# A change to a kernel

A Trainium2 kernel in raw Bass. Each change is traced through the code before it is run; then its result is given, and at the end why.

## The inputs

From the reference program:

~~~python
D_MODEL = 1024
BATCH = 1
SEQ = 256
DEPTH = 4
DEC_BATCH = 8
DEC_SEQ = 8
PAST_LEN = 2048
PAGE_SIZE = 128
N_MIXERS = 3
N_SGU_LAYERS = (DEPTH + 2) // 3
N_RET_LAYERS = (DEPTH + 1) // 3
N_GLA_LAYERS = DEPTH // 3
SGU_CHUNK = 128
SGU_WIDTH = D_MODEL
SGU_GROUPS = 4
RET_HEADS = 4
RET_DK = D_MODEL // RET_HEADS
RET_DV = 2 * D_MODEL // RET_HEADS
RET_CHUNK = 128
ROPE_BASE = 10000.0
GLA_HEADS = 4
GLA_DK = D_MODEL // 2 // GLA_HEADS
GLA_DV = D_MODEL // GLA_HEADS
GLA_GATE_RANK = 16
GLA_TAU = 16.0
GLA_CHUNK = 64
PEER_HEADS = 8
PEER_NKEYS = 128
PEER_EXPERTS = PEER_NKEYS * PEER_NKEYS
PEER_QDIM = 256
PEER_TOPK = 16
PEER_BLOCK = 256
DN_ALPHA = (2.0 * DEPTH) ** 0.25
DN_BETA = (8.0 * DEPTH) ** -0.25
LN_EPS = 1e-5
kernel_name = 'hybrid_sgu_retnet_gla_peer_step'
F32 = jnp.float32
~~~

The reference program's inputs, by name, type and shape:

~~~text
x_prompt: float32 [1, 256, 1024]
x_sample: float32 [8, 8, 1024]
state_ret: float32 [1, 8, 4, 256, 512]
state_gla: float32 [1, 8, 4, 128, 256]
sgu_w_in: float32 [2, 1024, 2048]
sgu_b_in: float32 [2, 2048]
sgu_v_g: float32 [2, 1024]
sgu_v_b: float32 [2, 1024]
sgu_w_s: float32 [2, 4, 128, 128]
sgu_b_s: float32 [2, 4, 128]
sgu_w_out: float32 [2, 1024, 1024]
ret_w_in: float32 [1, 1024, 6144]
ret_gn_g: float32 [1, 2048]
ret_w_out: float32 [1, 2048, 1024]
gla_w_in: float32 [1, 1024, 3088]
gla_w_a2: float32 [1, 16, 512]
gla_b_a: float32 [1, 512]
gla_rms_g: float32 [1, 256]
gla_w_out: float32 [1, 1024, 1024]
peer_w_q: float32 [4, 1024, 2048]
peer_keys_a: float32 [4, 128, 128]
peer_keys_b: float32 [4, 128, 128]
peer_u: float32 [4, 16384, 1024]
peer_v: float32 [4, 16384, 1024]
ln_g: float32 [4, 2, 1024]
ln_b: float32 [4, 2, 1024]
~~~

## The kernel

This version passes the check below. Parts that the changes do not touch are left out, as marked.

~~~python
from collections import namedtuple
from contextlib import ExitStack, contextmanager
import numpy as np
import concourse.bass as bass
from concourse import mybir
F32 = mybir.dt.float32
F16 = mybir.dt.float16
U32 = mybir.dt.uint32
ALU = mybir.AluOpType
ACT = mybir.ActivationFunctionType
AX = mybir.AxisListType.X
D = 1024
KT = D // 128
PROMPT, NB, LS = 256, 8, 8
SAMPLE = NB * LS
T = PROMPT + SAMPLE
ROWS = [128, 128, SAMPLE]
TILES = [(0, 128), (128, 128), (256, SAMPLE)]
DEPTH = 4
PAST = 2048
H = 4
EPS = 1e-5
ALPHA = (2.0 * DEPTH) ** 0.25
GROUP = 512
# ... lines 25 to 30 stand in the diff
LOWEST = -3.0e38
Job = namedtuple("Job", "col kind dest func bias scale width")
def ret_log_decay():
    return np.log1p(-np.exp2(-5.0 - np.arange(H))).astype(np.float32)
def shape_constants():
    f = np.float32
    def exp(x):
        return np.exp(x.astype(np.float64)).astype(f)
    pos = np.concatenate([np.arange(PROMPT), np.tile(PAST + np.arange(LS), NB)]).astype(f)
    inv = (10000.0 ** (-np.arange(0, 256, 2) / 256)).astype(f)
    ang = (pos[None, :] * inv[:, None]).astype(f)
    lg = ret_log_decay()
    step = np.concatenate([np.arange(128), np.arange(128), np.tile(np.arange(LS), NB)]).astype(f)
    size = np.concatenate([np.full(PROMPT, 128), np.full(SAMPLE, LS)]).astype(f)
    cross = exp((step + 1)[None, :] * lg[:, None])
    keep = exp((size - 1 - step)[None, :] * lg[:, None]) / f(16)
    rel = np.arange(128)[None, :] - np.arange(128)[:, None]
    decay = np.where(rel >= 0, exp(np.maximum(rel, 0).astype(f)[None] * lg[:, None, None]) / f(16), 0).astype(f)
# ... lines 49 to 62 left out
    rows = np.ones((128, 1), f)
    return {
        "c_cos": np.cos(ang.astype(np.float64)).astype(f),
        "c_sin": np.sin(ang.astype(np.float64)).astype(f),
        "c_cross": (rows[:, None] * cross[None]).astype(f),
# ... lines 68 to 72 left out
        "c_memcol": (rows[:, None] * member.T[None]).astype(f),
        "c_levels": np.ascontiguousarray(np.stack(levels).astype(f).transpose(1, 0, 2)),
        "c_start": (rows * start[None]).astype(f),
        "c_dec": (rows[:, None] * dec[None]).astype(f),
        "c_ident": np.eye(128, dtype=f),
        "c_iota": (rows * np.arange(NK)[None]).astype(f),
        "c_ones": np.ones((1, 128), f),
    }
def build(nc, io, out):
# ... lines 82 to 88 left out
    def linker(eng, sem):
        n = [0]
        def link(ins):
            n[0] += 1
            ins.then_inc(sem, 1)
            eng.wait_ge(sem, n[0])
# ... lines 95 to 98 left out
    ps = root.enter_context(nc.psum_tensor("ps", [128, 8, 512], F32))
# ... lines 100 to 121 left out
    def emit_transpose_copies(act, s, banks):
        n = 0
        for i, (t0, r) in enumerate(TILES):
            for q in range(KT // 4):
                act.wait_ge(s.tp, n + 1)
                nc.scalar.copy(x_T[:, 4 * q:4 * q + 4, t0:t0 + r],
# ... lines 128 to 130 left out
    def emit_high_parts(act, s):
        act.wait_ge(s.tp_used, 3 * KT // 4)
        for q in range(KT // 4):
            nc.scalar.copy(x_hi[:, 4 * q:4 * q + 4, :], x_T[:, 4 * q:4 * q + 4, :]).then_inc(s.hi, 1)
    def emit_low_parts(dve, s):
        for q in range(KT // 4):
            dve.wait_ge(s.hi, q + 1)
            nc.vector.tensor_tensor(x_lo[:, 4 * q:4 * q + 4, :], x_T[:, 4 * q:4 * q + 4, :],
                                    x_hi[:, 4 * q:4 * q + 4, :], ALU.subtract)
# ... lines 140 to 161 left out
    def project_in(w, jobs):
# ... lines 163 to 168 left out
        with ExitStack() as ctx, phase("w0", "w1", "w_hi", "w_lo", "out", "out_used") as (block, s):
# ... lines 170 to 183 left out
            def _(pe):
                for n, (g, j, f) in enumerate(units):
# ... lines 186 to 191 left out
                    parts = ((w_hi, x_hi), (w_hi, x_lo), (w_lo, x_hi))
                    if j.kind == "feature":
                        m = min(128, j.width - 128 * f)
                        for k in range(KT):
                            for e, (ww, xx) in enumerate(parts):
# ... lines 197 to 199 left out
                    else:
                        t0, r = TILES[f]
                        for k in range(KT):
                            for e, (ww, xx) in enumerate(parts):
# ... lines 204 to 211 left out
            def _(act):
                def split(g):
# ... lines 214 to 217 left out
                    for k in range(0, KT, KT // 2):
                        nc.scalar.activation(w_hi[:, g % 2, k:k + KT // 2, 0:j.width],
                                             w_in[:, g % 2, k:k + KT // 2, 0:j.width], ACT.Copy, scale=W_SCALE
                                             ).then_inc(s.w_hi, 1)
                split(0)
                for n, (g, j, f) in enumerate(units):
# ... lines 224 to 229 left out
                    nc.scalar.activation(dst, ps[0:dst.shape[0], n % 6, 0:width], j.func, bias=bias,
                                         scale=j.scale / W_SCALE).then_inc(s.out_used, 1)
            @block.vector
            def _(dve):
                for g, j in enumerate(jobs):
                    for k in range(0, KT, KT // 2):
                        dve.wait_ge(s.w_hi, 2 * g + k // (KT // 2) + 1)
                        at = (slice(None), g % 2, slice(k, k + KT // 2), slice(0, j.width))
                        nc.vector.scalar_tensor_tensor(out=w_lo[at], in0=w_in[at], scalar=W_SCALE, in1=w_hi[at],
                                                       op0=ALU.mult, op1=ALU.subtract).then_inc(s.w_lo, 1)
    def job(col, kind, dest, func=None, bias=None, scale=1.0, width=GROUP):
        return Job(col, kind, dest, func or ACT.Copy, bias, scale, width)
    def project_out(w, src, kt):
        with ExitStack() as ctx, phase("w0", "w1", "w2", "w3", "hi", "lo", "src_hi", "out") as (block, s):
# ... lines 244 to 250 left out
            def _(sp):
                for k in range(kt):
                    if k >= 4:
                        sp.wait_ge(s.lo, k - 3)
                    sp.dma_start(w_in[:, k % 4, :], w[128 * k:128 * k + 128, :]).then_inc(w_sem[k % 4], 16)
            @block.scalar
            def _(act):
                for k in range(kt):
                    nc.scalar.copy(s_hi[:, k, :], src[:, k, :]).then_inc(s.src_hi, 1)
# ... lines 260 to 262 left out
                    nc.scalar.activation(w_hi[:, k % 4, :], w_in[:, k % 4, :], ACT.Copy, scale=W_SCALE
                                         ).then_inc(s.hi, 1)
            @block.vector
            def _(dve):
                for k in range(kt):
                    dve.wait_ge(s.src_hi, k + 1)
                    nc.vector.tensor_tensor(s_lo[:, k, :], src[:, k, :], s_hi[:, k, :], ALU.subtract)
                    dve.wait_ge(s.hi, k + 1)
                    nc.vector.scalar_tensor_tensor(out=w_lo[:, k % 4, :], in0=w_in[:, k % 4, :], scalar=W_SCALE,
                                                   in1=w_hi[:, k % 4, :], op0=ALU.mult, op1=ALU.subtract
                                                   ).then_inc(s.lo, 1)
            @block.tensor
            def _(pe):
                for k in range(kt):
                    pe.wait_ge(s.lo, k + 1)
# ... lines 278 to 285 left out
    def residual_norm(layer, which):
        with ExitStack() as ctx, phase("loaded", "step", "var", "std", "affine", "gain", "ready",
# ... lines 288 to 301 left out
            def _(dve):
                link = linker(dve, s.step)
# ... lines 304 to 312 left out
                for i, (t0, r) in enumerate(TILES):
# ... lines 314 to 317 left out
                    link(nc.vector.tensor_scalar(x, x, mv[0:r, i, 0:1], rs[0:r, i:i + 1], ALU.subtract, ALU.mult))
# ... lines 319 to 339 left out
    def sgu(j, layer):
        w_in, w_out = io["sgu_w_in"][j], io["sgu_w_out"][j]
        with ExitStack() as ctx:
# ... lines 343 to 380 left out
            jobs = [job(GROUP * g, "feature", lambda f, g=g: u_T[:, 4 * g + f, :], ACT.Gelu_apprx_tanh,
                        b_col[:, 4 * g:4 * g + 4]) for g in range(2)]
            jobs += [job(D + GROUP * g, "token", lambda i, g=g: v[0:ROWS[i], i, GROUP * g:GROUP * g + GROUP],
                         ACT.Gelu_apprx_tanh, b_row[:, D + GROUP * g:D + GROUP * g + GROUP]) for g in range(2)]
            project_in(w_in, jobs)
            with phase("step", "var", "std", "gain", "ready", "mix", "mix_used", "stored") as (block, s):
# ... lines 387 to 391 left out
                def _(dve):
                    link = linker(dve, s.step)
# ... lines 394 to 398 left out
                    for i, (t0, r) in enumerate(TILES):
# ... lines 400 to 403 left out
                        link(nc.vector.tensor_scalar(row, row, mv[0:r, i, 0:1], rs[0:r, i:i + 1],
                                                     ALU.subtract, ALU.mult))
# ... lines 406 to 442 left out
    def recurrent(kd, width, chunks, att, qc, qm, kp, km, dec, v, gate_T, gain, centre, state_in, state_out_p,
# ... lines 444 to 452 left out
        with ExitStack() as ctx, phase("in0", "in1", "in2", "o0", "o1", "o2", "p_out", "kv", "state",
                                       "heads", "step", "var", "std", "norm", "tp", "tp_used") as (block, s):
# ... lines 455 to 489 left out
            def _(pe):
# ... lines 491 to 505 left out
                for h in range(H):
# ... lines 507 to 509 left out
                    for i in range(2):
# ... lines 511 to 514 left out
                        for c in mine:
                            lo, hi = chunks[c][1:]
# ... lines 517 to 522 left out
                            for k in range(kd):
                                update((h, "p", c, k), kp[lo:hi, i, h, 128 * k:128 * k + 128], v[lo:hi, i, ve])
# ... lines 525 to 539 left out
            def _(dve):
                link = linker(dve, s.step)
                for h in range(H):
# ... lines 543 to 582 left out
                    for i, (t0, r) in enumerate(TILES):
                        dve.wait_ge(s.std, 3 * h + i + 1)
                        link(nc.vector.reciprocal(rs[0:r, h, i:i + 1], sd[0:r, h, i:i + 1]))
                        if centre:
                            ins = nc.vector.tensor_scalar(o_n[0:r, i, :], ps[0:r, i, 0:width], mv[0:r, h, i, 0:1],
                                                          rs[0:r, h, i:i + 1], ALU.subtract, ALU.mult)
# ... lines 589 to 605 left out
    def retention(j, layer):
        with ExitStack() as cg:
            g_T = sb("g_T", [128, 16, T], ctx=cg)
            with ExitStack() as ctx:
# ... lines 610 to 627 left out
                with ExitStack() as cq:
                    with phase("loaded", "step", "pstep", "q_rot", "k_rot", "sc", "sc_used", "kt", "kt_used", "qs"
# ... lines 630 to 648 left out
                        def rotate(tt, link, a, tmp):
# ... lines 650 to 656 left out
                            tt(a0, a0, tmp[:, 0], ALU.subtract)
                            return tt(a1, a1, tmp[:, 1], ALU.add)
                        @block.vector
                        def _(dve):
                            link = linker(dve, s.step)
# ... lines 662 to 731 left out
    def gla(j, layer):
        with ExitStack() as cg:
            g_T = sb("g_T", [128, 8, T], ctx=cg)
            with ExitStack() as ctx:
# ... lines 736 to 743 left out
                with ExitStack() as cq:
# ... lines 745 to 747 left out
                    jobs = [job(0, "feature", lambda f: q_T[:, f, :], scale=128 ** -0.5),
# ... lines 749 to 755 left out
                    with phase("loaded", "step", "z", "z_sb", "az", "ez", "l1", "cum", "dif", "mag", "ex", "lev", "sc",
# ... lines 757 to 804 left out
                        def _(act):
# ... lines 806 to 812 left out
                            nc.scalar.activation(ex[:], az[:], ACT.Exp, scale=-1.0).then_inc(s.ez, 1)
                            act.wait_ge(s.ez, 1)
                            nc.scalar.activation(dif[:], ex[:], ACT.Ln, bias=1.0).then_inc(s.l1, 1)
                            for lv in range(1, LEVELS):
# ... lines 817 to 821 left out
                                nc.scalar.activation(ex[:], dif[:], ACT.Exp, scale=-1.0 / 16).then_inc(s.ex, 1)
                            act.wait_ge(s.dif, LEVELS)
                            act.wait_ge(s.lev, LEVELS)
                            nc.scalar.activation(ex[:], dif[:], ACT.Exp, scale=-1.0 / 16).then_inc(s.ex, 1)
                            act.wait_ge(s.kdec, 1)
                            nc.scalar.activation(dif[:], cum[:], ACT.Exp, scale=1.0 / 16).then_inc(s.ex, 1)
                            nc.scalar.activation(dec[:], last_b[:], ACT.Exp, scale=1.0 / 16)
# ... lines 829 to 832 left out
                        def _(dve):
                            link = linker(dve, s.step)
# ... lines 835 to 838 left out
                            link(nc.vector.tensor_tensor(z[:], z[:], dif[:], ALU.subtract))
# ... lines 840 to 846 left out
                            def spread(b):
# ... lines 848 to 851 left out
                                return nc.vector.tensor_tensor(o, a, mid, ALU.subtract)
# ... lines 853 to 881 left out
                            for c in range(4):
                                cc = slice(64 * c, 64 * c + 64)
                                nc.vector.tensor_tensor(dif[:, :, cc], cum[:, :, cc],
                                                        cum[:, :, 64 * c + 63:64 * c + 64].to_broadcast([128, H, 64]),
                                                        ALU.subtract)
                            for h in range(H):
                                a = cum[:, h, PROMPT:T].rearrange("p (n c) -> p n c", c=LS)
                                ins = nc.vector.tensor_tensor(dif[:, h, PROMPT:T].rearrange("p (n c) -> p n c", c=LS), a,
                                                              a[:, :, LS - 1:LS].to_broadcast([128, NB, LS]),
                                                              ALU.subtract)
# ... lines 892 to 918 left out
    def peer(layer):
        with ExitStack() as ctx:
# ... lines 921 to 925 left out
            u_in = sb("u_in", [128, 2, KT, 128], ctx=ctx)
            u_hi = sb("u_hi", [128, 2, KT, 128], F16, ctx=ctx)
            u_lo = sb("u_lo", [128, 2, KT, 128], F16, ctx=ctx)
            first = sb("first", [128, QUARTER, T], ctx=ctx)
            peer_choose(layer, ea_T, eb_T, gh_T, gl_T, iota, u_in, u_hi, u_lo, first)
            peer_experts(layer, ea_T, eb_T, gh_T, gl_T, iota, u_in, u_hi, u_lo, first)
        with ExitStack() as ctx:
            y_T = sb("y_T", [128, KT, T], ctx=ctx)
            with phase("moved", "x") as (block, s):
                @block.scalar
                def _(act):
                    scale = W_SCALE / (V_SCALE * G_SCALE)
                    nc.scalar.activation(y_T[:, :, 0:PROMPT], ps[:, 0:4, :].rearrange("p a (b t) -> p (a b) t", b=2),
                                         ACT.Copy, scale=scale)
                    nc.scalar.activation(y_T[:, :, PROMPT:T], ps[:, 4, :].rearrange("p (b t) -> p b t", b=KT),
                                         ACT.Copy, scale=scale)
            with phase("x") as (block, s):
                @block.tensor
                def _(pe):
                    for i, (t0, r) in enumerate(TILES):
                        for f in range(KT):
                            nc.tensor.transpose(ps[0:r, 2 * i + f // 4, 128 * (f % 4):128 * (f % 4) + 128],
                                                y_T[:, f, t0:t0 + r], ident[:])
# ... lines 949 to 955 stand in the diff
                                       "ready", "tp", "tp_used", "hi") as (block, s):
            w_in = sb("w_in", [128, 2, KT, QW], ctx=ctx)
            w_hi = sb("w_hi", [128, 2, KT, QW], F16, ctx=ctx)
            w_lo = sb("w_lo", [128, 2, KT, QW], F16, ctx=ctx)
            q_T = sb("q_T", [128, 2 * PH, T], ctx=ctx)
            keys = sb("keys", [128, 2, NK], ctx=ctx)
            sc = sb("sc", [128, SLOTS, 4, NK], ctx=ctx)
            sc2 = sb("sc2", [128, 4, NK], ctx=ctx)
            val = sb("val", [128, 2, 2, PK], ctx=ctx)
            idx = sb("idx", [128, 2, 2, PK], U32, ctx=ctx)
            idf = sb("idf", [128, 2, 2, PK], F16, ctx=ctx)
            cand = sb("cand", [128, 2, PK, PK], ctx=ctx)
            cand2 = sb("cand2", [128, 2, PK, PK], ctx=ctx)
            hot = sb("hot", [128, 2, 2, PK, PK], F16, ctx=ctx)
            keys_no = sb("keys_no", [128, NK], ctx=ctx)
            best = sb("best", [128, 2, PK], ctx=ctx)
            ci = sb("ci", [128, 2, PK], U32, ctx=ctx)
            ij = sb("ij", [128, 2, 2, PK], U32, ctx=ctx)
# ... lines 974 to 979 left out
            w_sem, w_lo_sem, u_sem = (s.w0, s.w1), (s.w_lo0, s.w_lo1), (s.u0, s.u1)
            w_q, u_tab = io["peer_w_q"][layer], io["peer_uT"]
            Q_BANK, S_BANK, TURN, H_BANK = 0, 2, 4, 5
            def in_order(eng, blocks, heads=None, weights=None, closing=None):
                for g, (lo, hi) in enumerate(RUNS):
                    if heads:
                        heads(g)
                    if lo == 0:
                        blocks(0)
                        lo = 1
                    if hi - 1 > lo:
                        with eng.Fori(lo, hi - 1) as n:
                            blocks(n * 2)
                    if closing and g == PH // 2 - 1:
                        closing()
                    blocks(2 * hi - 2)
                    if weights:
                        weights(g)
            def by_pool(hd):
                return hd % 2 == 1 and hd > 1
# ... lines 1000 to 1006 stand in the diff
                    if hd >= 2:
                        sp.wait_ge(w_lo_sem[hd % 2], hd // 2)
                    sp.dma_start(w_in[:, hd % 2], w_q[:, QW * hd:QW * hd + QW].rearrange("(k p) n -> p k n", p=128)
                                 ).then_inc(w_sem[hd % 2], 16)
                def load_u(c, p):
                    if not early(c):
                        sp.wait_ge(s.ul, c - 1)
                    sp.dma_start(u_in[:, p], u_tab[bass.ds(c + layer * NK, 1)].rearrange("o p k e -> p (o k) e")
                                 ).then_inc(u_sem[p], 16)
                load_w(0)
                load_w(1)
                for m, name in enumerate(("peer_keys_aT", "peer_keys_bT")):
                    sp.dma_start(keys[:, m, :], io[name][layer]).then_inc(s.loaded, 16)
                sp.dma_start(keys_no[:], io["c_iota"]).then_inc(s.loaded, 16)
                load_u(0, 0)
                load_u(1, 1)
                load_w(2)
                load_w(3)
# ... lines 1025 to 1028 left out
                def blocks(c):
                    if not final(c):
                        load_u(c + 2, 0)
                        load_u(c + 3, 1)
                in_order(sp, blocks, weights=weights)
            @block.scalar
            def _(act):
                def split_w(hd):
                    p = hd % 2
                    act.wait_ge(w_sem[p], 16 * (hd // 2 + 1))
                    if by_pool(hd):
                        nc.scalar.activation(w_in[:, p], w_in[:, p], ACT.Copy, scale=W_SCALE).then_inc(s.w_sc, 1)
# ... lines 1041 to 1043 left out
                    nc.scalar.activation(w_hi[:, p], w_in[:, p], ACT.Copy, scale=1.0 if by_pool(hd) else W_SCALE
                                         ).then_inc(s.w_hi, 1)
                def scale_u(c, p):
                    act.wait_ge(u_sem[p], (c - p) * 8 + 16)
                    nc.scalar.activation(u_in[:, p], u_in[:, p], ACT.Copy, scale=U_SCALE).then_inc(s.us, 1)
                def high_u(c, p):
                    act.wait_ge(s.us, c + 1)
                    if not early(c):
                        act.wait_ge(s.h, c - 1)
                    nc.scalar.copy(u_hi[:, p], u_in[:, p]).then_inc(s.uh, 1)
# ... lines 1054 to 1067 left out
                def queries(hd):
                    for n in (2 * hd, 2 * hd + 1):
                        act.wait_ge(s.q, n + 1)
                        nc.scalar.activation(q_T[:, n, :], ps[:, Q_BANK + n % 2, 0:T], ACT.Copy,
                                             scale=1.0 / W_SCALE).then_inc(s.q_used, 1)
                def blocks(c):
                    for p in range(2):
                        if not final(c):
                            scale_u(c + p + 2, p)
                            high_u(c + p + 2, p)
                        act.wait_ge(s.h, c + p + 1)
                        nc.scalar.activation(first[:, bass.ds(c + p, 1), :].rearrange("p o t -> p (o t)"),
                                             ps[:, H_BANK + p, 0:T], ACT.Gelu_apprx_tanh, scale=1.0 / U_SCALE
                                             ).then_inc(s.gelu, 1)
                def scores(g):
                    for i, (t0, r) in enumerate(TILES):
# ... lines 1084 to 1087 left out
                        nc.scalar.copy(sc[0:r, m % SLOTS], ps[0:r, S_BANK + m % 2, :].rearrange("p (e n) -> p e n", e=4)
# ... lines 1089 to 1093 left out
                in_order(act, blocks, heads, closing=exponentials)
                for i, (t0, r) in enumerate(TILES):
                    act.wait_ge(s.tp, i + 1)
                    for m in range(3):
                        nc.scalar.copy(dsts[m][:, t0:t0 + r], ps[:, TURN, 128 * m:128 * m + r]).then_inc(s.tp_used, 1)
                act.wait_ge(s.tp_used, 9)
                nc.scalar.copy(gh_T[:], gt_T[:]).then_inc(s.hi, 1)
            @block.gpsimd
            def _(pool):
                def low_w(hd):
                    pool.wait_ge(s.w_hi, hd + 1)
                    nc.gpsimd.tensor_tensor(w_lo[:, 1], w_in[:, 1], w_hi[:, 1], ALU.subtract).then_inc(s.w_lo1, 1)
                def low_u(c, p):
                    pool.wait_ge(s.uh, c + 1)
                    nc.gpsimd.tensor_tensor(u_lo[:, p], u_in[:, p], u_hi[:, p], ALU.subtract).then_inc(s.ul, 1)
# ... lines 1109 to 1113 left out
                def blocks(c):
                    if not final(c):
                        low_u(c + 2, 0)
                        low_u(c + 3, 1)
                in_order(pool, blocks, weights=weights)
            @block.tensor
            def _(pe):
# ... lines 1121 to 1137 left out
                def blocks(c):
                    for p in range(2):
                        pe.wait_ge(s.uh, c + p + 1)
                        pe.wait_ge(s.ul, c + p + 1)
                        if not early(c):
                            pe.wait_ge(s.gelu, c + p - 1)
                        for k in range(KT):
                            dst = ps[:, H_BANK + p, 0:T]
                            nc.tensor.matmul(dst, u_hi[:, p, k, :], x_hi[:, k, :], start=(k == 0), stop=False)
                            nc.tensor.matmul(dst, u_hi[:, p, k, :], x_lo[:, k, :], start=False, stop=False)
                            last = nc.tensor.matmul(dst, u_lo[:, p, k, :], x_hi[:, k, :], start=False,
                                                    stop=(k == KT - 1))
                        last.then_inc(s.h, 1)
# ... lines 1151 to 1163 left out
                in_order(pe, blocks, heads)
# ... lines 1165 to 1173 left out
            def _(dve):
                link = linker(dve, s.step)
# ... lines 1176 to 1192 left out
                def choose(g, i):
# ... lines 1194 to 1208 left out
                    nc.vector.tensor_tensor(pick[0:r, i, 2, heads], best[0:r],
                                            best[0:r, :, 0:1].to_broadcast([r, 2, PK]), ALU.subtract
                                            ).then_inc(s.shift, 1)
                    rows = [r, 4 * PK, PK]
                    link(nc.vector.tensor_tensor(
                        hot[0:r].rearrange("p m h a b -> p (m h a) b"),
                        ijf[0:r].rearrange("p m h (k o) -> p (m h k) o", o=1).to_broadcast(rows),
                        iota[0:r, 0:PK, 0].rearrange("p (o k) -> p o k", o=1).to_broadcast(rows), ALU.is_equal))
# ... lines 1217 to 1221 left out
                def low_w(hd):
                    p = hd % 2
                    dve.wait_ge(s.w_hi, hd + 1)
                    nc.vector.scalar_tensor_tensor(out=w_lo[:, p], in0=w_in[:, p], scalar=W_SCALE, in1=w_hi[:, p],
                                                   op0=ALU.mult, op1=ALU.subtract).then_inc(w_lo_sem[p], 1)
                low_w(0)
                low_w(1)
                dve.wait_ge(s.loaded, 48)
                link(nc.vector.tensor_copy(iota[:], keys_no[:].rearrange("p (k o) -> p k o", o=1)
                                           .to_broadcast([128, NK, 2])))
                for g in range(PH // 2):
                    for i in range(3):
                        choose(g, i)
                        if i == 0 and 2 * g + 2 < PH:
                            low_w(2 * g + 2)
                for i, (t0, r) in enumerate(TILES):
                    dve.wait_ge(s.exp, i + 1)
                    link(nc.vector.tensor_reduce(tot[0:r, i], pick[0:r, i, 2], AX, ALU.add))
                    link(nc.vector.reciprocal(inv[0:r, i], tot[0:r, i]))
                    nc.vector.scalar_tensor_tensor(out=pick[0:r, i, 2], in0=pick[0:r, i, 2], scalar=G_SCALE,
                                                   in1=inv[0:r, i].rearrange("p (h o) -> p h o", o=1)
                                                   .to_broadcast([r, PH, PK]), op0=ALU.mult, op1=ALU.mult
                                                   ).then_inc(s.ready, 1)
                dve.wait_ge(s.hi, 1)
                nc.vector.tensor_tensor(gl_T[:], gt_T[:], gh_T[:], ALU.subtract)
# ... lines 1247 to 1253 stand in the diff
            v_lo = sb("v_lo", [128, 2, D], F16, ctx=ctx)
            ge = sb("ge", [128, 2, T], ctx=ctx)
            w = sb("w", [128, 2, T], ctx=ctx)
            w_hi = sb("w_hi", [128, 2, T], F16, ctx=ctx)
            w_lo = sb("w_lo", [128, 2, T], F16, ctx=ctx)
            hot_b = sb("hot_b", [128, 2, GT // 2, NK, 2], F16, ctx=ctx)
            hot = sb("hot", [128, 2, GT // 2, QUARTER, 2], F16, ctx=ctx)
            hot_hi = sb("hot_hi", [128, 2, GT // 2, QUARTER, 2], F16, ctx=ctx)
            hot_lo = sb("hot_lo", [128, 2, GT // 2, QUARTER, 2], F16, ctx=ctx)
            u_sem, v_sem = (s.u0, s.u1), (s.v0, s.v1)
            H_BANK, G_BANK = 5, 7
            def number(q, c):
                return c + QUARTER * q
# ... lines 1267 to 1277 stand in the diff
                return iota[:, k0:k0 + width].rearrange("p (o k) e -> p o k e", o=1).to_broadcast(
                    [128, GT // 2, width, 2])
            def scatter_vector(dve, q, c, p):
# ... lines 1281 to 1289 stand in the diff
                                        ).then_inc(s.rows, 1)
# ... lines 1291 to 1296 stand in the diff
            def scatter_tensor(pe, q, c, p):
                n = number(q, c)
                pe.wait_ge(s.rows, n + 1)
                pe.wait_ge(s.cols, n + 1)
                if not (q == 0 and isinstance(c, int) and c < 1):
                    pe.wait_ge(s.g_used, n)
                for e in range(GT):
                    dst = ps[:, G_BANK, QUARTER * e:QUARTER * e + QUARTER]
                    rows = hot_b[:, p, e // 2, :, e % 2]
                    nc.tensor.matmul(dst, rows, hot_hi[:, p, e // 2, :, e % 2], start=True, stop=False)
                    last = nc.tensor.matmul(dst, rows, hot_lo[:, p, e // 2, :, e % 2], start=False, stop=True)
                last.then_inc(s.g, 1)
            def scatter_scalar(act, q, c, p):
                n = number(q, c)
                act.wait_ge(s.g, n + 1)
                if q >= 2:
                    act.wait_ge(s.w, QUARTER * (q - 1))
                nc.scalar.copy(gates[:, q % 2, :, bass.ds(c * GT, GT)],
                               ps[:, G_BANK, 0:GT * QUARTER].rearrange("p (t a) -> p a t", a=QUARTER)
                               ).then_inc(s.g_used, 1)
            def load_u(sp, q, c, p):
                if u_later(q, c):
                    sp.wait_ge(s.ul, u_number(q, c) - 1)
                sp.dma_start(u_in[:, p], u_tab[bass.ds(c + (layer * NK + QUARTER * q), 1)]
                             .rearrange("o p k e -> p (o k) e")).then_inc(u_sem[p], 16)
            def load_v(sp, q, c, p):
                if later(q, c):
                    sp.wait_ge(s.vl, number(q, c) - 1)
                sp.dma_start(v_in[:, p], v_tab[bass.ds(c + (layer * NK + QUARTER * q), 1)]
                             .rearrange("o e d -> e (o d)")).then_inc(v_sem[p], 16)
            def u_high(act, q, c, p):
                act.wait_ge(u_sem[p], (u_number(q, c) - p) * 8 + 16)
# ... lines 1329 to 1334 stand in the diff
                    act.wait_ge(s.y, number(q, c) - 1)
                nc.scalar.activation(v_hi[:, p], v_in[:, p], ACT.Copy, scale=V_SCALE).then_inc(s.vh, 1)
            def u_low(dve, q, c, p):
                dve.wait_ge(s.uh, u_number(q, c) + 1)
                nc.vector.scalar_tensor_tensor(out=u_lo[:, p].rearrange("p k e -> p (k e)"),
                                               in0=u_in[:, p].rearrange("p k e -> p (k e)"), scalar=U_SCALE,
                                               in1=u_hi[:, p].rearrange("p k e -> p (k e)"), op0=ALU.mult,
                                               op1=ALU.subtract).then_inc(s.ul, 1)
            def v_low(dve, q, c, p):
                dve.wait_ge(s.vh, number(q, c) + 1)
                nc.vector.scalar_tensor_tensor(out=v_lo[:, p], in0=v_in[:, p], scalar=V_SCALE, in1=v_hi[:, p],
                                               op0=ALU.mult, op1=ALU.subtract).then_inc(s.vl, 1)
            def gelu(act, q, c, p):
                if q > 0:
                    n = number(q, c)
                    act.wait_ge(s.h, u_number(q, c) + 1)
                    if u_later(q, c):
                        act.wait_ge(s.w, n - 1)
                    nc.scalar.activation(ge[:, p], ps[:, H_BANK + p, 0:T], ACT.Gelu_apprx_tanh, scale=1.0 / U_SCALE
                                         ).then_inc(s.gelu, 1)
            def w_high(act, q, c, p):
                n = number(q, c)
                act.wait_ge(s.w, n + 1)
                if later(q, c):
                    act.wait_ge(s.y, n - 1)
                nc.scalar.copy(w_hi[:, p], w[:, p]).then_inc(s.wh, 1)
            def gate(dve, q, c, p):
# ... lines 1362 to 1367 stand in the diff
                src = ge[:, p] if q > 0 else first[:, bass.ds(c, 1), :].rearrange("p o t -> p (o t)")
                nc.vector.tensor_tensor(w[:, p], src,
                                        gates[:, q % 2, bass.ds(c, 1), :].rearrange("p o t -> p (o t)"), ALU.mult
                                        ).then_inc(s.w, 1)
            def w_low(pool, q, c, p):
                pool.wait_ge(s.wh, number(q, c) + 1)
                nc.gpsimd.tensor_tensor(w_lo[:, p], w[:, p], w_hi[:, p], ALU.subtract).then_inc(s.wl, 1)
            def product_u(pe, q, c, p):
                n = u_number(q, c)
                pe.wait_ge(s.uh, n + 1)
                pe.wait_ge(s.ul, n + 1)
                if u_later(q, c):
                    pe.wait_ge(s.gelu, n - 1)
                for k in range(KT):
                    dst = ps[:, H_BANK + p, 0:T]
                    nc.tensor.matmul(dst, u_hi[:, p, k, :], x_hi[:, k, :], start=(k == 0), stop=False)
                    nc.tensor.matmul(dst, u_hi[:, p, k, :], x_lo[:, k, :], start=False, stop=False)
                    last = nc.tensor.matmul(dst, u_lo[:, p, k, :], x_hi[:, k, :], start=False, stop=(k == KT - 1))
                last.then_inc(s.h, 1)
            def product_v(pe, q, c, p):
                n = number(q, c)
                begin = isinstance(n, int) and n == 0
                end = isinstance(n, int) and n == NK - 1
# ... lines 1391 to 1393 left out
                    for m, (vv, ww) in enumerate(((v_hi, w_hi), (v_hi, w_lo), (v_lo, w_hi))):
                        lhs = vv[:, p, 128 * f:128 * f + 128]
                        nc.tensor.matmul(ps[:, f // 2, 256 * (f % 2):256 * (f % 2) + 256], lhs, ww[:, p, 0:PROMPT],
                                         start=(begin and m == 0 and f % 2 == 0), stop=(end and m == 2),
                                         skip_group_check=True)
                        last = nc.tensor.matmul(ps[:, 4, SAMPLE * f:SAMPLE * f + SAMPLE], lhs, ww[:, p, PROMPT:T],
                                                start=(begin and m == 0 and f == 0), stop=(end and m == 2),
                                                skip_group_check=True)
                last.then_inc(s.y, 1)
            def pairs(eng, q, head, tail, pair):
                if head:
                    pair(q, 0)
                with eng.Fori(1 if head else 0, QUARTER // 2 - (1 if tail else 0)) as n:
                    pair(q, n * 2)
                if tail:
                    pair(q, QUARTER - 2)
            def each_pair(eng, pair, begin=None):
                for q in range(4):
# ... lines 1412 to 1417 stand in the diff
                at_end = isinstance(c, int) and c + p + by >= QUARTER
# ... lines 1419 to 1424 stand in the diff
                            load_u(sp, q, c + p, p)
                        load_v(sp, q, c + p, p)
# ... lines 1427 to 1437 stand in the diff
                        if w_next(c, p):
                            gelu(act, q, c + p + 1, 1 - p)
                        if u_ahead(q, c, p, 2):
                            u_high(act, *block_at(q, c + p + 2), p)
                        if not (done and p):
                            v_high(act, q, c + p + 1, 1 - p)
                        if w_next(c, p):
                            w_high(act, q, c + p + 1, 1 - p)
                        if q < 3:
                            scatter_scalar(act, q + 1, c + p, p)
                def begin(q):
                    gelu(act, q, 0, 0)
                    w_high(act, q, 0, 0)
# ... lines 1451 to 1460 stand in the diff
                    for p in range(2):
                        if q < 3:
                            scatter_vector(dve, q + 1, c + p, p)
                        if w_next(c, p):
                            gate(dve, q, c + p + 1, 1 - p)
                        if u_ahead(q, c, p, 2):
                            u_low(dve, *block_at(q, c + p + 2), p)
                        if not (done and p):
                            v_low(dve, q, c + p + 1, 1 - p)
# ... lines 1470 to 1479 stand in the diff
                            scatter_pool(pool, q + 1, c + p, p)
                        if w_next(c, p):
                            w_low(pool, q, c + p + 1, 1 - p)
# ... lines 1483 to 1492 stand in the diff
                            product_u(pe, *block_at(q, c + p + 1), 1 - p)
                        if q < 3:
                            scatter_tensor(pe, q + 1, c + p, p)
                        product_v(pe, q, c + p, p)
                each_pair(pe, pair)
    with root:
        yield_layers = (sgu, retention, gla)
        for layer in range(DEPTH):
            yield_layers[layer % 3](layer // 3, layer)
            peer(layer)
        with phase("stored") as (block, s):
            @block.sync
            def _(sp):
                sp.dma_start(out[0].rearrange("b (i p) d -> p (b i) d", p=128), x_tok[:, 0:2, :]
                             ).then_inc(s.stored, 16)
                sp.dma_start(out[1].rearrange("b l d -> (b l) d"), x_tok[0:SAMPLE, 2, :]).then_inc(s.stored, 16)
                sp.wait_ge(s.stored, 32)
_PLAIN = ["x_prompt", "x_sample", "state_ret", "state_gla", "sgu_w_in", "sgu_b_in", "sgu_v_g", "sgu_v_b", "sgu_b_s",
# ... lines 1511 to 1536 left out
~~~

## The check

Each version is built for the chip and then run in the instruction-level simulator with its race detector on. The run must end, and the outputs must be finite and agree with the reference within bounds. A version can fail by a data race, a semaphore race, a deadlock, NaN or inf, wrong values, a read of memory that it has not written, or a refusal by the build. The simulator fills memory that was never written with NaN and refuses most reads of bytes that still belong to an earlier tile.

## Change 1, to the kernel above

~~~diff
--- before.py
+++ after.py
@@ -25,6 +25,7 @@
 LEVELS = 7
 PH, PK, NK = 8, 16, 128
 QUARTER = NK // 4
+UNDER = 28
 GT = T // QUARTER
 U_SCALE, V_SCALE, G_SCALE = 64.0, 16.0, 16.0
 W_SCALE = 64.0
@@ -949,7 +950,7 @@
         residual_norm(layer, 1)
     def peer_choose(layer, ea_T, eb_T, gh_T, gl_T, iota, u_in, u_hi, u_lo, first):
         QW = 2 * NK
-        RUNS = ((0, 2), (2, 5), (5, 8), (8, QUARTER // 2))
+        RUNS = ((0, 2), (2, 5), (5, 8), (8, UNDER // 2))
         SLOTS = 6
         with ExitStack() as ctx, phase("loaded", "w0", "w1", "w_sc", "w_hi", "w_lo0", "w_lo1", "q", "q_used", "u0", "u1", "us",
                                        "uh", "ul", "h", "gelu", "sc", "sc_sb", "free", "step", "picked", "shift", "exp",
@@ -1000,7 +1001,7 @@
             def early(c):
                 return isinstance(c, int) and c < 2
             def final(c):
-                return isinstance(c, int) and c == QUARTER - 2
+                return isinstance(c, int) and c == UNDER - 2
             @block.sync
             def _(sp):
                 def load_w(hd):
@@ -1247,7 +1248,7 @@
     def peer_experts(layer, ea_T, eb_T, gh_T, gl_T, iota, u_in, u_hi, u_lo, first):
         u_tab, v_tab = io["peer_uT"], io["peer_v"]
         with ExitStack() as ctx, phase("u0", "u1", "v0", "v1", "uh", "ul", "vh", "vl", "h", "gelu", "w", "wh", "wl",
-                                       "y", "eq", "rows", "cols", "g", "g_used") as (block, s):
+                                       "y", "eq", "rows", "cols", "g", "g_used", "us") as (block, s):
             gates = sb("gates", [128, 2, QUARTER, T], ctx=ctx)
             v_in = sb("v_in", [128, 2, D], ctx=ctx)
             v_hi = sb("v_hi", [128, 2, D], F16, ctx=ctx)
@@ -1267,11 +1268,11 @@
             def later(q, c):
                 return not (q == 0 and isinstance(c, int) and c < 2)
             def u_number(q, c):
-                return number(q, c) - QUARTER
+                return number(q, c) - UNDER
             def block_at(q, c):
                 return (q + 1, c - QUARTER) if isinstance(c, int) and c >= QUARTER else (q, c)
             def u_later(q, c):
-                return not (q == 1 and isinstance(c, int) and c < 2)
+                return not (q == 0 and u_number(q, c) < 2)
             def spread(x, width, t):
                 return x[:, t].rearrange("p (t o e) -> p t o e", o=1, e=2).to_broadcast([128, GT // 2, width, 2])
             def numbers(k0, width):
@@ -1281,9 +1282,11 @@
                 n = number(q, c)
                 t = bass.ds(c * GT, GT)
                 if later(q, c):
-                    dve.wait_ge(s.g, n - 1)
+                    dve.wait_ge(s.cols, n - 1)
                 nc.vector.tensor_tensor(hot[:, p], numbers(QUARTER * q, QUARTER), spread(ea_T, QUARTER, t),
                                         ALU.is_equal).then_inc(s.eq, 1)
+                if later(q, c):
+                    dve.wait_ge(s.g, n - 1)
                 nc.vector.tensor_tensor(hot_b[:, p], numbers(0, NK), spread(eb_T, NK, t), ALU.is_equal)
                 dve.wait_ge(s.eq, n + 1)
                 nc.vector.tensor_tensor(hot_hi[:, p], hot[:, p], spread(gh_T, QUARTER, t), ALU.mult
@@ -1291,6 +1294,8 @@
             def scatter_pool(pool, q, c, p):
                 n = number(q, c)
                 t = bass.ds(c * GT, GT)
+                if later(q, c):
+                    pool.wait_ge(s.g, n - 1)
                 pool.wait_ge(s.eq, n + 1)
                 nc.gpsimd.tensor_tensor(hot_lo[:, p], hot[:, p], spread(gl_T, QUARTER, t), ALU.mult
                                         ).then_inc(s.cols, 1)
@@ -1329,6 +1334,21 @@
                 if u_later(q, c):
                     act.wait_ge(s.h, u_number(q, c) - 1)
                 nc.scalar.activation(u_hi[:, p], u_in[:, p], ACT.Copy, scale=U_SCALE).then_inc(s.uh, 1)
+            def u_opening_scalar(act, c, p):
+                n = u_number(0, c)
+                act.wait_ge(u_sem[p], (n - p) * 8 + 16)
+                nc.scalar.activation(u_in[:, p], u_in[:, p], ACT.Copy, scale=U_SCALE).then_inc(s.us, 1)
+                act.wait_ge(s.us, n + 1)
+                if n >= 2:
+                    act.wait_ge(s.h, n - 1)
+                nc.scalar.copy(u_hi[:, p], u_in[:, p]).then_inc(s.uh, 1)
+            def gelu_opening(act, c, p):
+                act.wait_ge(s.h, u_number(0, c) + 1)
+                nc.scalar.activation(first[:, c, :], ps[:, H_BANK + p, 0:T], ACT.Gelu_apprx_tanh, scale=1.0 / U_SCALE
+                                     ).then_inc(s.gelu, 1)
+            def u_opening_pool(pool, c, p):
+                pool.wait_ge(s.uh, u_number(0, c) + 1)
+                nc.gpsimd.tensor_tensor(u_lo[:, p], u_in[:, p], u_hi[:, p], ALU.subtract).then_inc(s.ul, 1)
             def v_high(act, q, c, p):
                 act.wait_ge(v_sem[p], (number(q, c) - p) * 8 + 16)
                 if later(q, c):
@@ -1362,6 +1382,8 @@
                 n = number(q, c)
                 if q > 0:
                     dve.wait_ge(s.gelu, u_number(q, c) + 1)
+                elif isinstance(c, int) and c == 0:
+                    dve.wait_ge(s.gelu, QUARTER - UNDER)
                 dve.wait_ge(s.g_used, QUARTER * (q + 1))
                 if later(q, c):
                     dve.wait_ge(s.wl, n - 1)
@@ -1412,6 +1434,19 @@
                     if begin:
                         begin(q)
                     pairs(eng, q, q <= 1, True, pair)
+            def opening(eng, step, blocks=None):
+                starts = range(UNDER, QUARTER, 2)
+                parts = len(starts) + 1
+                bounds = [(QUARTER // 2) * i // parts for i in range(parts + 1)]
+                for i in range(parts):
+                    if i and blocks:
+                        blocks(starts[i - 1])
+                    lo = bounds[i]
+                    if i == 0:
+                        step(0)
+                        lo = 1
+                    with eng.Fori(lo, bounds[i + 1]) as n:
+                        step(n * 2)
             def w_next(c, p):
                 return not (isinstance(c, int) and c + p == QUARTER - 1)
             def u_ahead(q, c, p, by):
@@ -1419,6 +1454,8 @@
                 return at_end if q == 0 else not (q == 3 and at_end)
             @block.sync
             def _(sp):
+                for c in range(UNDER, QUARTER):
+                    load_u(sp, 0, c, c % 2)
                 def pair(q, c):
                     for p in range(2):
                         if q > 0:
@@ -1427,11 +1464,18 @@
                 each_pair(sp, pair)
             @block.scalar
             def _(act):
-                v_high(act, 0, 0, 0)
-                def opening(q, c):
+                def step(c):
                     scatter_scalar(act, 0, c, 0)
                     scatter_scalar(act, 0, c + 1, 1)
-                pairs(act, 0, True, False, opening)
+                def blocks(c):
+                    for p in range(2):
+                        if c + p + 2 < QUARTER:
+                            u_opening_scalar(act, c + p + 2, p)
+                        gelu_opening(act, c + p, p)
+                u_opening_scalar(act, UNDER, 0)
+                u_opening_scalar(act, UNDER + 1, 1)
+                opening(act, step, blocks)
+                v_high(act, 0, 0, 0)
                 def pair(q, c):
                     done = q == 3 and isinstance(c, int) and c == QUARTER - 2
                     for p in range(2):
@@ -1451,10 +1495,10 @@
                 each_pair(act, pair, begin)
             @block.vector
             def _(dve):
-                def opening(q, c):
+                def step(c):
                     scatter_vector(dve, 0, c, 0)
                     scatter_vector(dve, 0, c + 1, 1)
-                pairs(dve, 0, True, False, opening)
+                opening(dve, step)
                 v_low(dve, 0, 0, 0)
                 def pair(q, c):
                     done = q == 3 and isinstance(c, int) and c == QUARTER - 2
@@ -1470,10 +1514,13 @@
                 each_pair(dve, pair, lambda q: gate(dve, q, 0, 0))
             @block.gpsimd
             def _(pool):
-                def opening(q, c):
+                def step(c):
                     scatter_pool(pool, 0, c, 0)
                     scatter_pool(pool, 0, c + 1, 1)
-                pairs(pool, 0, True, False, opening)
+                def blocks(c):
+                    for p in range(2):
+                        u_opening_pool(pool, c + p, p)
+                opening(pool, step, blocks)
                 def pair(q, c):
                     for p in range(2):
                         if q < 3:
@@ -1483,10 +1530,13 @@
                 each_pair(pool, pair, lambda q: w_low(pool, q, 0, 0))
             @block.tensor
             def _(pe):
-                def opening(q, c):
+                def step(c):
                     scatter_tensor(pe, 0, c, 0)
                     scatter_tensor(pe, 0, c + 1, 1)
-                pairs(pe, 0, True, False, opening)
+                def blocks(c):
+                    product_u(pe, 0, c, 0)
+                    product_u(pe, 0, c + 1, 1)
+                opening(pe, step, blocks)
                 def pair(q, c):
                     for p in range(2):
                         if u_ahead(q, c, p, 1):
~~~

### Trace

1. Hunks in order.
 - `UNDER = 28` is new.
 - `RUNS` in `peer_choose` ends at `UNDER // 2` = 14, and `final` moves to c == 26.
 - `peer_experts` gets a semaphore `us`.
 - `u_number` subtracts 28, and `u_later` is rewritten.
 - `scatter_vector` waits `s.cols` before `hot` and `s.g` only before `hot_b`; `scatter_pool` gains its own `s.g` wait.
 - New helpers `u_opening_scalar`, `gelu_opening` and `u_opening_pool` touch `u_in`, `u_hi`, `u_lo`, `first` and PSUM banks 5 and 6.
 - `gate` waits `s.gelu` for 4 at q 0, c 0.
 - `opening` replaces `pairs` for quarter 0's scatter on four engines. SP loads blocks 28 to 31 first, and `v_high(0,0,0)` moves behind the opening.

2. Coverage in `peer_choose`. The last run is (8, 14): `Fori(8, 13)` gives c = 16, 18, 20, 22, 24, then `blocks(26)`. `blocks(24)` loads and splits 26 and 27; `blocks(26)` is final, so it loads nothing and only finishes 26 and 27. Thus `first[0..27]` is written. The changed predicate is shared by SP, ACT and Pool, and PE's `blocks` does not use it. Lines 1025 to 1028 and 1151 to 1163 are left out; nothing printed there counts 32 blocks. `closing` still fires at g == 3.

3. Coverage in the opening. `starts` is [28, 30], `parts` 3, `bounds` 0, 5, 10, 16. The steps are c = 0; 2 to 8; then `blocks(28)`; 10 to 18; `blocks(30)`; 20 to 30. All 32 scatter blocks occur once, at the same places on each engine, and DVE merely lacks the `blocks` calls.

4. First trip of the new u pipeline. `u_number(0,28)` = 0, (0,29) = 1, (0,30) = 2, (0,31) = 3. SP issues 28 and 29 without a wait, since `u_later` is false below 2. ACT waits `u_sem[0]` for 16 and `u_sem[1]` for (1-1)*8+16 = 16. It scales `u_in` in place, increments `us`, waits for `us` 1 or 2, and writes `u_hi`; the in-place write is finished before the read. Pool then waits `uh` 1 and 2 and writes `u_lo` from fp32 and fp16 SBUF operands, with no PSUM operand. PE waits `uh` and `ul`.

5. Second trip. Could the DMA of 30 overwrite `u_in[0]` under a reader? SP waits `s.ul` for 1. Pool's subtraction for 28 has then finished, and it waited on ACT's copy through `uh`. The second DMA on `u0` starts after the first has fully landed, so the two do not share increments; ACT expects 2*8+16 = 32. Block 31 has the same form: `ul` 2, `u_sem[1]` 2*8+16 = 32.
 - `u_hi[0]` is rewritten after `act.wait_ge(s.h, n - 1)`, h of 1, which is PE's last read for 28.
 - `u_lo[0]` is rewritten by Pool with no h wait of its own. Its `uh` wait of 3 follows ACT's h wait, so the order is carried.

6. PSUM. `product_u(28)` writes bank 5 and `product_u(29)` bank 6; 320 fp32 columns fit a bank of 512. The scatter uses bank 7 with 10*32 = 320 columns. The PSUM page says a collision concerns the same bank and quadrant, and a `first_mm` clears only its own bank, so the three banks do not disturb one another. ACT reads bank 5 only at h 1. `product_u(30)` waits `gelu` for 1 and `product_u(31)` for 2, so the reuse is ordered.

7. Does the interleaving lock up? At `blocks(28)` PE has issued scatter 9, which needs `g_used` 9 and `cols` 10; ACT and Pool supply both before their own `blocks(28)`. PE needs `ul` 1 and 2; Pool needs `uh` 1 and 2, issued by ACT at the very start. ACT's `u_opening_scalar(30)` needs DMA 30, which needs `ul` 1, and then h 1 from PE; neither depends on ACT progressing further. Block 31 needs `ul` 2 and h 2, likewise available. PE's scatter 11 needs `g_used` 11, given after ACT's `blocks(28)`, and that needs h 2, already issued. At `blocks(30)` the product needs `uh` 3, `ul` 3 and `gelu` 1; ACT produced the first and last earlier, and Pool reaches 30 after scatter 19. SP reaches `load_v` after `ul` 2, and `v_high` now stands behind the opening. No cycle appears.

8. The weakened `hot` guard. Block n writes `hot[:, p]` after `cols` n-1, so Pool's `hot_lo` read of block n-2 is finished. The other reader, DVE's `hot_hi` of n-2, is no longer covered by `s.g`. Is it ordered? Both are DVE instructions, and DVE is a strict FIFO. Between them DVE issues eq of n-1 and then waits `s.eq` for n, so a later DVE instruction has completed before eq of n issues. That closes it. PE reads `hot_b`, `hot_hi` and `hot_lo`, not `hot`. The first two are written after DVE's `s.g` wait of n-1, and `hot_lo` after Pool's own new wait. For n = 2 the values are `cols` 1 and `g` 1, both from block 0. Pool formerly inherited the g dependency through `eq`, so its explicit wait adds no new edge to the graph.

9. Hand-over to quarter 1. `u_number(1,0)` = 4. SP waits `ul` 3, block 30's low part. `u_sem[0]` must reach 4*8+16 = 48, the third DMA on it. `u_high` waits h 3. `product_u` waits `uh` 5, `ul` 5 and `gelu` 3, so bank 5 was drained by block 30's gelu. Block (1,1) gives 5: `ul` 4, `u_sem[1]` (5-1)*8+16 = 48, `gelu` 4. These agree.
 `u_later` is now always true for q of 1 and above, so `gelu(1,0)` waits `w` 31 and (1,1) `w` 32. Quarter 0 supplies 32 gates; ACT's `w_high` of block 31 has already waited for 32, so neither stalls.

10. `ul` now has two incrementers, Pool four times and then DVE. Can a wait mix them? DVE's fifth needs `uh` 5. ACT issues that after `gelu_opening(31)` waited h 4, and PE's fourth product waited `ul` 4. Pool's increments all precede DVE's.

11. `first[28..31]`: `gate(0, 0)` waits `gelu` for 32-28 = 4 before any DVE read of `first`, and later gates follow it on DVE. In quarter 1 `gelu` must reach 5, which is the first new increment.
 Scaling: the opening scales `u_in` in place and subtracts unscaled; `u_high` and `u_low` use raw reloaded data with `U_SCALE`. `gelu_opening` divides by `U_SCALE`. The values agree.

12. Register operands: with q > 0, `u_later` short-circuits on `q == 0`; with q == 0 every u call has an integer c, because `u_ahead` at quarter 0 is taken only at the end and `block_at` maps it to quarter 1. No comparison on a register arises. One more semaphore causes no pressure visible here.

13. No fault is found. The riskiest new access is the early write of `hot[:, p]`, closed by `dve.wait_ge(s.cols, n - 1)` for Pool and by DVE's own order with `dve.wait_ge(s.eq, n + 1)` for `hot_hi`. What remains is the left-out lines in `peer_choose`. The forecast is a pass.

Verdict before the run: it passes the check (chance of passing: 88 in 100).

### Result

The version passed the check.

## Why change 1 passed

A near version deadlocked:

~~~text
DeadlockException: Deadlock detected!
simulate(): machine quiescent with 47 timeline(s) still parked — deadlock:
  core 0 I-3587: parked on SemWait { wait: SyncWait { sync_type: semaphore, id: 105, ant_name: Some("ul_3554"), wait_mode: sem_ge_imm, wait_value: Some(1), wait_reg: None }, receive_overhead_ns: 0 }
  core 0 I-3761: parked on SemWait { wait: SyncWait { sync_type: semaphore, id: 102, ant_name: Some("v0_3551"), wait_mode: sem_ge_imm, wait_value: Some(16), wait_reg: None }, receive_overhead_ns: 8 }
[cut]
~~~

From that version to this one:

~~~diff
--- before.py
+++ after.py
@@ -1465,5 +1465,4 @@
             @block.scalar
             def _(act):
-                v_high(act, 0, 0, 0)
                 def step(c):
                     scatter_scalar(act, 0, c, 0)
@@ -1477,4 +1476,5 @@
                 u_opening_scalar(act, UNDER + 1, 1)
                 opening(act, step, blocks)
+                v_high(act, 0, 0, 0)
                 def pair(q, c):
                     done = q == 3 and isinstance(c, int) and c == QUARTER - 2
~~~

The place most likely to break is the new start-up order. SP now runs `for c in range(UNDER, QUARTER): load_u(sp, 0, c, c % 2)` before any `load_v`. Its third load, block 30, waits for `s.ul` at `u_number(0,30) - 1` = 1. Only Pool's `u_opening_pool` raises `ul` that early. It needs `uh`, which ACT raises in `u_opening_scalar`. So ACT must not need a V tile before that. In this version ACT opens with `u_opening_scalar(act, UNDER, 0)` and calls `v_high(act, 0, 0, 0)` only after `opening(act, step, blocks)`, so SP's loads 30 and 31 are freed and `load_v` is reached.

The near version kept `v_high` first. Its `act.wait_ge(v_sem[p], (number(q, c) - p) * 8 + 16)` is a wait for 16 on `v0`, the printed wait of I-3761. I-3587 waits for `ul` at 1, likely SP's load of block 30. ACT waited for a load queued behind SP, and SP waited for a chain that starts with ACT. The message names no engines; the code fixes the pair.

The deciding rule comes from the code: each engine's waits run in its program order, so a wait may not stand ahead of the increments its producer needs. In the kernel before the change `load_v` had no such wait ahead of it.

On a chip. No chip run of this version is shown, and a pass in the simulator leaves that open.

The trace in hindsight. The forecast was right. Step 7 decided it, with "SP reaches `load_v` after `ul` 2, and `v_high` now stands behind the opening". That is the line whose other placement deadlocked, though the step did not spell out the cycle it avoids. The recounts hold: 5, 10, 16 for `bounds`, 48 for `u_sem[0]` at block (1,0), and 4 for the `gate` wait. Steps 2 and 13 rested partly on left-out lines in `peer_choose`; the pass settles those for the simulator. The early write of `hot`, ranked riskiest in step 13, is closed, but the run shows the start-up order to be the more fragile place.

To carry over. When a change puts waiting loads at the head of a DMA queue, check that every consumer which raises what those loads wait for does so before its own first wait on a load queued later.
